# A change to a kernel

A Trainium2 kernel in Tile. Each change is traced through the code before it is run; then its result is given, and at the end why.

## The inputs

From the reference program:

~~~python
D_MODEL = 2048
BATCH = 1
SEQ = 256
DEPTH = 1
NSA_HEADS = 8
NSA_KV_GROUPS = 2
NSA_HPG = NSA_HEADS // NSA_KV_GROUPS
NSA_HEAD_DIM = 128
NSA_WIDTH = NSA_HEADS * NSA_HEAD_DIM
NSA_KV_WIDTH = NSA_KV_GROUPS * NSA_HEAD_DIM
CMP_BLOCK = 32
CMP_STRIDE = 16
CMP_HIDDEN = 256
SEL_BLOCK = 64
SEL_TOP_N = 16
SEL_FORCE = 1000.0
WINDOW = 512
NSA_QBLOCK = 32
GDN_HEADS = 8
GDN_HEAD_DIM = 128
GDN_WIDTH = GDN_HEADS * GDN_HEAD_DIM
CONV_WIDTH = 4
GDN_CHUNK = 64
REL_BUCKETS = 32
REL_MAX_DIST = 128
D_FF = 4 * D_MODEL
NORM_EPS = 1e-6
IN_SPLIT_SIZES = (NSA_WIDTH, 6 * NSA_KV_WIDTH, 3 * NSA_HEADS, 3 * GDN_WIDTH, GDN_WIDTH, GDN_HEADS, GDN_HEADS, 2 * D_MODEL)
IN_COLS = NSA_WIDTH + 6 * NSA_KV_WIDTH + 3 * NSA_HEADS + 3 * GDN_WIDTH + GDN_WIDTH + GDN_HEADS + GDN_HEADS + 2 * D_MODEL
kernel_name = 'hybrid_nsa_gdn_block'
_drawn_inputs = setup_inputs
def setup_inputs(seed: int = 0) -> dict:
    key = jax.random.key(seed)
    k = jax.random.split(key, 21)
    f32 = jnp.float32
    L = DEPTH
    def normal(kk, shape, scale):
        return jax.random.normal(kk, shape, f32) * scale
    cmp_in = CMP_BLOCK * NSA_HEAD_DIM
    dt = jnp.exp(jax.random.uniform(k[12], (L, GDN_HEADS), f32, math.log(1e-3), math.log(1e-1)))
    return {
        'x': normal(k[0], (BATCH, SEQ, D_MODEL), 1.0),
        'rel_table': normal(k[1], (REL_BUCKETS, NSA_HEADS), 0.5),
        'ln1_w': 1.0 + normal(k[2], (L, D_MODEL), 0.02),
        'w_in': normal(k[3], (L, D_MODEL, IN_COLS), D_MODEL ** -0.5),
        'cmp_pe_k': normal(k[4], (L, CMP_BLOCK, NSA_HEAD_DIM), 0.1),
        'cmp_pe_v': normal(k[5], (L, CMP_BLOCK, NSA_HEAD_DIM), 0.1),
        'cmp_w1_k': normal(k[6], (L, cmp_in, CMP_HIDDEN), cmp_in ** -0.5),
        'cmp_w2_k': normal(k[7], (L, CMP_HIDDEN, NSA_HEAD_DIM), CMP_HIDDEN ** -0.5),
        'cmp_w1_v': normal(k[8], (L, cmp_in, CMP_HIDDEN), cmp_in ** -0.5),
        'cmp_w2_v': normal(k[9], (L, CMP_HIDDEN, NSA_HEAD_DIM), CMP_HIDDEN ** -0.5),
        'conv_w': normal(k[10], (L, CONV_WIDTH, 3 * GDN_WIDTH), CONV_WIDTH ** -0.5),
        'a_log': jnp.log(jax.random.uniform(k[11], (L, GDN_HEADS), f32, 1.0, 16.0)),
        'dt_bias': dt + jnp.log(-jnp.expm1(-dt)),
        'gdn_norm_w': 1.0 + normal(k[13], (L, GDN_HEAD_DIM), 0.02),
        'w_pa': normal(k[14], (L, NSA_WIDTH, D_MODEL), NSA_WIDTH ** -0.5),
        'w_pb': normal(k[15], (L, GDN_WIDTH, D_MODEL), GDN_WIDTH ** -0.5),
        'w_o': normal(k[16], (L, D_MODEL, D_MODEL), D_MODEL ** -0.5),
        'ln2_w': 1.0 + normal(k[17], (L, D_MODEL), 0.02),
        'w_up': normal(k[18], (L, D_MODEL, D_FF), D_MODEL ** -0.5),
        'w_down': normal(k[19], (L, D_FF, D_MODEL), D_FF ** -0.5),
        'ln_f_w': 1.0 + normal(k[20], (D_MODEL,), 0.02),
    }
def setup_inputs(seed=0):
    import zlib
    import numpy as np
    out = dict(_drawn_inputs(seed))
    spreads = {}
    factors = {'ln1_w': 4.618,
     'cmp_pe_k': 23.29,
     'cmp_pe_v': 28.456,
     'gdn_norm_w': 8.0,
     'ln2_w': 12.946,
     'ln_f_w': 8.258,
     'rel_table': 3.308}
    for name, (base, spread) in spreads.items():
        noise = np.random.default_rng([zlib.crc32(name.encode()), seed]).standard_normal(out[name].shape)
        drawn = base * np.exp(spread * noise) if base else spread * noise
        out[name] = jnp.asarray(drawn.astype(out[name].dtype))
    for name, factor in factors.items():
        out[name] = (out[name] * factor).astype(out[name].dtype)
    return out
~~~

## The kernel

This version passes the check below.

~~~python
import math
from contextlib import ExitStack
import numpy as np
import concourse.bass as bass
import concourse.tile as tile
from concourse import mybir
import concourse._compat as _compat
def _warn_once_fixed(msg, *args, **kwargs):
    kwargs.pop("level", None)
_compat.warn_once_per_call_stack = _warn_once_fixed
_compat.log.warn_once_per_call_stack = _warn_once_fixed
F32 = mybir.dt.float32
FR = mybir.dt.float32r
BF = mybir.dt.bfloat16
AF = mybir.ActivationFunctionType
OP = mybir.AluOpType
AX = mybir.AxisListType
T = 256
D = 2048
KD = D // 128
H = 8
HD = 128
EPS = 1e-6
NEG = -1e30
NCMP = 15
LOOK = 6
VEC_LN, VEC_CONV, VEC_NORM, VEC_ADT, VEC_PE, VEC_W2 = 0, 48, 144, 145, 161, 225
NVEC = 737
SCALE = HD ** -0.5
class Unit:
    def __init__(self, src, gemm, evac=None, cols=2048, prep=None):
        self.src, self.gemm, self.evac, self.cols, self.prep = src, gemm, evac or {}, cols, prep
def build(tc, xt, lnv, vecs, rel, onehot, win, wsm, wc, wpab, wo, wup, wdn, out):
    nc = tc.nc
    ctx = ExitStack()
    V, S, G, PE = nc.vector, nc.scalar, nc.gpsimd, nc.tensor
    cst = ctx.enter_context(tc.tile_pool(name="cst", bufs=1))
    dram = ctx.enter_context(tc.tile_pool(name="dr", bufs=1, space=bass.MemoryType.DRAM))
    stream = ctx.enter_context(tc.tile_pool(name="stream", bufs=1))
    tmp = ctx.enter_context(tc.tile_pool(name="tmp", bufs=1))
    hold = ctx.enter_context(tc.tile_pool(name="hold", bufs=1))
    psum = ctx.enter_context(tc.tile_pool(name="psum", bufs=1, space=bass.MemoryType.PSUM))
    ctx.enter_context(tc.manual_schedule())
    def sideps(name="sp"):
        return psum.tile([128, 512], F32, name=name, tag="side", bufs=4)
    def gps(name="gp"):
        return psum.tile([128, 512], F32, name=name, tag="gemm", bufs=3)
    def act(o, i, f, **kw):
        return S.activation(o, i, f, **kw)
    raws = {}
    units = []
    blocks = []
    def load_unit(u, q=None):
        un = units[u]
        if u not in raws:
            raws[u] = stream.tile([128, un.cols], F32, name="raw", tag="raw", bufs=3)
        if q is None:
            nc.sync.dma_start(out=raws[u], in_=un.src)
        else:
            w = slice(q * un.cols // 4, (q + 1) * un.cols // 4)
            nc.sync.dma_start(out=raws[u][:, w], in_=un.src[:, w])
    whs, wls = {}, {}
    def split(b):
        u, q = blocks[b]
        w = units[u].cols // 4
        raw = raws[u][:, q * w:(q + 1) * w]
        wh = whs[b] = stream.tile([128, w], FR, name="wh", tag="wh", bufs=LOOK + 1)
        wl = wls[b] = stream.tile([128, w], FR, name="wl", tag="wl", bufs=LOOK + 1)
        act(wh, raw, AF.Copy)
        V.tensor_tensor(wl, raw, wh.bitcast(F32), op=OP.subtract)
    lnt = cst.tile([128, 3, KD], F32, name="lnt")
    nc.scalar.dma_start(out=lnt, in_=lnv)
    xT = hold.tile([128, KD, T], F32, name="xT", tag="o32")
    ln1, ln2, lnf = lnt[:, 0], lnt[:, 1], lnt[:, 2]
    xs = hold.tile([128, KD, 2 * T], FR, name="xs", tag="xs")
    vec = cst.tile([128, NVEC], F32, name="vec")
    ident = cst.tile([128, 128], F32, name="ident")
    identb = cst.tile([128, 128], BF, name="identb")
    ones = cst.tile([128, 128], F32, name="ones")
    tri = cst.tile([128, 128], F32, name="tri")
    strict = cst.tile([128, 128], F32, name="strict")
    maskneg = cst.tile([128, 128], BF, name="maskneg")
    lmask = cst.tile([128, 3, 128], F32, name="lmask")
    id16 = cst.tile([16, 16, 16], F32, name="id16")
    sel = cst.tile([60, 30], F32, name="sel")
    half = cst.tile([128, 2], F32, name="half")
    mhalf = cst.tile([128, 2], F32, name="mhalf")
    cpad = [cst.tile([128, 260], F32, name=f"cpad{i}") for i in range(3)]
    pcs = [cst.tile([128, 2, 128], F32, name=f"pc{i}") for i in range(2)]
    kall = cst.tile([128, 2, 527], F32, name="kall")
    vall = cst.tile([128, 2, 2, 2, 128], F32, name="vall")
    vcp = cst.tile([128, 2, 128], F32, name="vcp")
    tabl = cst.tile([33, 8], F32, name="tabl")
    zs = cst.tile([128, T], F32, name="zs")
    R = cst.tile([128, T], F32, name="R")
    R2 = R
    sqs = cst.tile([128, T], F32, name="sqs")
    gb = cst.tile([128, 2, 40], F32, name="gb")
    gg = cst.tile([128, 2, 8], F32, name="gg")
    eG = cst.tile([128, 8], F32, name="eG")
    neG = cst.tile([128, 8], F32, name="neG")
    eR = cst.tile([128, 8], F32, name="eR")
    tvec = dram.tile([8, 512], F32, name="tvec")
    tskew = dram.tile([128, 8, 512], F32, name="tskew")
    ldr = [dram.tile([128, 2, 128], F32, name=f"ldr{i}") for i in range(3)]
    zdr = [dram.tile([128, 2, 128], F32, name=f"zdr{i}") for i in range(3)]
    G.memset(half, 0.5)
    def consts_pool():
        G.memset(ones, 1.0)
        G.memset(zs, 0.0)
        G.memset(mhalf, -0.5)
        G.affine_select(ident, ones, pattern=[[1, 128]], compare_op=OP.is_equal, fill=0.0, base=0,
                        channel_multiplier=-1)
        G.affine_select(tri, ones, pattern=[[1, 128]], compare_op=OP.is_ge, fill=0.0, base=0,
                        channel_multiplier=-1)
        G.affine_select(strict, ones, pattern=[[-1, 128]], compare_op=OP.is_gt, fill=0.0, base=0,
                        channel_multiplier=1)
        G.affine_select(maskneg, zs[:, :128], pattern=[[1, 128]], compare_op=OP.is_ge, fill=NEG, base=0,
                        channel_multiplier=-1)
        G.affine_select(id16, ones[:16, :].rearrange("p (a b) -> p a b", a=8)[:, 0:1, :].to_broadcast([16, 16, 16]),
                        pattern=[[1, 16], [-1, 16]], compare_op=OP.is_equal, fill=0.0, base=0,
                        channel_multiplier=0)
        G.tensor_copy(identb, ident)
        G.memset(lmask, 0.0)
        for b in range(4):
            G.memset(lmask[32 * b:32 * b + 16, 0, 32 * b + 16:32 * b + 32], -1.0)
        for b in range(2):
            G.memset(lmask[64 * b:64 * b + 32, 1, 64 * b + 32:64 * b + 64], -1.0)
        G.memset(lmask[0:64, 2, 64:128], -1.0)
        for c in cpad:
            G.memset(c[:, 0:4], 0.0)
        for p in pcs:
            G.memset(p, 0.0)
        G.tensor_tensor(sel, ident[:60, 0:30], ident[:60, 30:60], op=OP.add)
    def row_stat(sq, dst, power):
        ps = sideps()
        for c in range(2):
            PE.matmul(ps[:, c * 128:(c + 1) * 128], sq[:, c * 128:(c + 1) * 128], ones, start=True, stop=True)
        col = tmp.tile([128, 2], F32, name="rc", tag="rc", bufs=2)
        V.tensor_scalar(col, ps[:, 0:256:128], 1.0 / D, EPS, op0=OP.mult, op1=OP.add)
        if power == -0.5:
            G.tensor_tensor(col, col, mhalf, op=OP.pow)
            yield
        else:
            V.reciprocal(col, col)
        dg = tmp.tile([128, 2, 128], F32, name="dg", tag="dg", bufs=1)
        for c in range(2):
            V.tensor_scalar(dg[:, c], ident, col[:, c:c + 1], None, op0=OP.mult)
        yield
        ps = sideps()
        PE.matmul(ps[:, :T], ones, dg.rearrange("p c t -> p (c t)"), start=True, stop=True)
        act(dst, ps[:, :T], AF.Copy)
    tasks = []
    def spawn(gen):
        tasks.append(gen)
    def start(gen):
        tasks.append(gen)
        advance(gen)
    def advance(g):
        try:
            next(g)
        except StopIteration:
            tasks.remove(g)
    def step_tasks():
        cnt["step"] += 1
        for g in list(tasks):
            advance(g)
    def mm3(ps, wh, wl, rhs, M, first, last):
        for j, r in enumerate(rhs):
            PE.matmul(ps[:M, :], wh[:, j * M:(j + 1) * M], r, start=(first and j == 0), stop=False)
            PE.matmul(ps[:M, :T], wl[:, j * M:(j + 1) * M], r[:, :T], start=False, stop=(last and j == 3))
    def dense(rhs, M=128, nq=4, tag=None):
        st = {}
        def gemm(q, wh, wl):
            if q % nq == 0:
                st["ps"] = gps() if tag is None else psum.tile([128, 512], F32, name="gp", tag=tag, bufs=1)
            mm3(st["ps"], wh, wl, [rhs(4 * q + j) for j in range(4)], M, q % nq == 0, q % nq == nq - 1)
            return st["ps"]
        return gemm
    def xsr(k):
        return xs[:, k, :]
    def psum_add(ps, M=128):
        a = tmp.tile([128, T], F32, name="a", tag="a", bufs=2)
        act(a[:M], ps[:M, T:2 * T], AF.Copy)
        t = tmp.tile([128, T], F32, name="t", tag="t", bufs=2)
        V.tensor_tensor(t[:M], ps[:M, :T], a[:M], op=OP.add)
        return t
    pool_a2 = tc.alloc_tile_pool(name="pa2", bufs=1)
    pool_a1 = tc.alloc_tile_pool(name="pa1", bufs=1)
    PG1 = {0: 6, .5: 8, 1: 12, 2: 6, 3: 1}
    PG2 = {0: 4, 1: 6, 1.5: 2, 2: 4, 3: 2, 4: 1}
    def page(shape, dt=F32, name="pg", kb=1):
        return pool_a1.tile(shape, dt, name=name, tag=f"g{int(2 * kb)}", bufs=PG1[kb])
    def pagea(shape, dt=F32, name="pg", kb=1):
        return pool_a2.tile(shape, dt, name=name, tag=f"a{int(2 * kb)}", bufs=PG2[kb])
    osp = {}
    th = {}
    pp = {}
    gk, gv, gz, qt, kc, vraw = {}, {}, {}, {}, {}, {}
    cnt = {"cp": 0, "pc": 0, "at": 0, "step": 0, "last": -9}
    done = set()
    def ev_gdn(h, which):
        def ev(ps):
            t = psum_add(ps)
            cp = cpad[cnt["cp"] % 3]
            cnt["cp"] += 1
            V.tensor_tensor(cp[:, 3:259], t, R, op=OP.mult)
            yield
            cw = vec[:, VEC_CONV:VEC_CONV + 96].rearrange("p (u j) -> p u j", j=4)[:, which * 8 + h, :]
            y = page([128, T], name="y")
            act(y, cp[:, 0:T], AF.Copy, scale=cw[:, 0:1])
            yield
            for j in range(1, 4):
                V.scalar_tensor_tensor(y, cp[:, j:j + T], cw[:, j:j + 1], y, op0=OP.mult, op1=OP.add)
            yield
            e = page([128, T], name="e")
            act(e, y, AF.Tanh)
            yield
            if which == 2:
                o = gv[h] = page([128, T], name="gv")
            else:
                if h not in gk:
                    gk[h] = page([128, 2, T], name="gkq", kb=2)
                o = gk[h][:, 1 - which, :]
            V.scalar_tensor_tensor(o, e, 1.0, y, op0=OP.add, op1=OP.mult)
            if which == 2:
                spawn(gdn(h))
        return ev
    def ev_z(h):
        def ev(ps):
            t = psum_add(ps)
            z = page([128, T], name="z")
            V.scalar_tensor_tensor(z, t, 0.5, R, op0=OP.mult, op1=OP.mult)
            yield
            e = page([128, T], name="ez")
            act(e, z, AF.Tanh)
            yield
            V.scalar_tensor_tensor(z, e, 1.0, z, op0=OP.add, op1=OP.mult)
            gz[h] = z
        return ev
    def ev_small(ps):
        t = psum_add(ps, 40)
        s = page([128, T], name="sm")
        V.tensor_tensor(s[:40], t[:40], R[:40], op=OP.mult)
        yield
        yield from small(s)
    def small(s):
        yield
        ps = sideps()
        for c in range(2):
            PE.transpose(ps[:, c * 40:(c + 1) * 40], s[:40, c * 128:(c + 1) * 128], ident[:40, :40])
        n = page([128, 2, 40], name="smn")
        V.tensor_copy(n.rearrange("p c k -> p (c k)"), ps[:, :80])
        act(gb, n, AF.Tanh, scale=0.5)
        V.tensor_scalar(gb, gb, 0.5, 0.5, op0=OP.mult, op1=OP.add)
        dtb = vec[:, VEC_ADT + 8:VEC_ADT + 16].rearrange("p (o h) -> p o h", o=1).to_broadcast([128, 2, 8])
        nal = page([128, 8], name="nal", kb=0)
        act(nal, vec[:, VEC_ADT:VEC_ADT + 8], AF.Exp)
        V.tensor_scalar(nal, nal, -1.0, None, op0=OP.mult)
        a = page([128, 2, 8], name="sa", kb=0)
        V.tensor_tensor(a, n[:, :, 24:32], dtb, op=OP.add)
        m = page([128, 6, 2, 8], name="sw")
        ab, e, y, dl, ln, ry = (m[:, i] for i in range(6))
        V.tensor_scalar(ab, a, 0.0, None, op0=OP.min)
        V.tensor_scalar(dl, a, 0.0, None, op0=OP.max)
        V.tensor_tensor(ab, ab, dl, op=OP.subtract)
        act(e, ab, AF.Exp)
        V.tensor_scalar(y, e, 1.0, None, op0=OP.add)
        act(ln, y, AF.Ln)
        V.reciprocal(ry, y)
        V.tensor_scalar(y, y, -1.0, None, op0=OP.add)
        V.tensor_tensor(e, e, y, op=OP.subtract)
        V.tensor_tensor(e, e, ry, op=OP.mult)
        V.tensor_tensor(ln, ln, e, op=OP.add)
        V.tensor_tensor(ln, ln, dl, op=OP.add)
        V.tensor_tensor(gg, ln, nal.rearrange("p (o h) -> p o h", o=1).to_broadcast([128, 2, 8]), op=OP.mult)
        yield
        ps = sideps()
        PE.matmul(ps[:, 0:8], tri, gg[:, 1, :], start=True, stop=True)
        PE.matmul(ps[:, 8:16], strict, gg[:, 0, :], start=True, stop=True)
        act(eG, ps[:, 0:8], AF.Exp)
        act(eR, ps[:, 8:16], AF.Exp)
        V.tensor_scalar(neG, eG, -1.0, None, op0=OP.mult)
        done.add("small")
    def gdn(h):
        while "small" not in done:
            yield
        def flat(t):
            return t.rearrange("p c t -> p (c t)")
        kq, vT = gk[h], gv[h]
        e1 = page([128, 2, 128], name="e1")
        for c in range(2):
            G.tensor_scalar(e1[:, c], strict, gg[:, c, h:h + 1], None, op0=OP.mult)
        yield
        pT = sideps("pT")
        for i in range(4):
            PE.transpose(pT[:, i * 128:(i + 1) * 128], kq[:, i // 2, (i % 2) * 128:(i % 2) * 128 + 128], ident)
        sq = page([128, 128], name="sq", kb=.5)
        ss = page([128, 16], name="ss", kb=0)
        for i in range(4):
            act(sq, pT[:, i * 128:(i + 1) * 128], AF.Square, accum_out=ss[:, i:i + 1])
        kn = page([128, 128], name="kn", kb=.5)
        V.tensor_copy(kn, pT[:, 0:128])
        yield
        V.tensor_scalar(ss[:, 4:8], ss[:, 0:4], EPS, None, op0=OP.add)
        V.reciprocal(ss[:, 10:12], ss[:, 4:6])
        V.tensor_tensor(ss[:, 10:12], ss[:, 10:12], gb[:, :, 32 + h], op=OP.mult)
        V.tensor_tensor(ss[:, 12:13], ss[:, 10:11], eR[:, h:h + 1], op=OP.mult)
        V.tensor_scalar(ss[:, 6:8], ss[:, 6:8], HD * EPS, EPS, op0=OP.mult, op1=OP.add)
        G.tensor_tensor(ss[:, 8:10], ss[:, 4:6], half, op=OP.pow)
        G.tensor_scalar(kn, kn, ss[:, 12:13], None, op0=OP.mult)
        pD = sideps("pD")
        PE.matmul(pD[:, :256], identb, maskneg.rearrange("p (o t) -> p o t", o=1).to_broadcast([128, 2, 128]),
                  start=True, stop=False)
        for c in range(2):
            PE.matmul(pD[:, c * 128:(c + 1) * 128], e1[:, c], tri, start=False, stop=(c == 1))
        dec = page([128, 2, 128], name="dec")
        act(flat(dec), pD[:, :256], AF.Exp)
        yield
        pK = sideps("pK")
        for c in range(2):
            PE.matmul(pK[:, c * 256:(c + 1) * 256], kq[:, 0, c * 128:(c + 1) * 128],
                      kq[:, :, c * 128:(c + 1) * 128], start=True, stop=True)
        lq = page([128, 2, 2, 128], name="lq", kb=2)
        for c in range(2):
            V.scalar_tensor_tensor(lq[:, c], pK[:, c * 256:(c + 1) * 256].rearrange("p (a t) -> p a t", a=2),
                                   ss[:, 10 + c:11 + c],
                                   dec[:, c:c + 1, :].to_broadcast([128, 2, 128]), op0=OP.mult, op1=OP.mult)
        ld, zd = ldr[h % 3], zdr[h % 3]
        nc.sync.dma_start(out=ld, in_=lq[:, :, 0, :])
        def diag(t, c):
            return bass.AP(tensor=t.tensor, offset=t.offset + c * 128, ap=[[16 * 256 + 16, 8], [256, 16], [1, 16]])
        fs = page([16, 3, 256], name="fs", kb=3)
        lb, tb, ft = (fs[:, i].rearrange("p (a b) -> p a b", a=16) for i in range(3))
        for c in range(2):
            nc.sync.dma_start(out=lb[c * 8:(c + 1) * 8], in_=diag(ld, c))
        yield
        pV = sideps("pV")
        for c in range(2):
            PE.transpose(pV[:, c * 128:(c + 1) * 128], vT[:, c * 128:(c + 1) * 128], ident)
        vs = page([128, 2, 128], name="vs")
        for c in range(2):
            act(vs[:, c], pV[:, c * 128:(c + 1) * 128], AF.Copy, scale=ss[:, 8 + c:9 + c])
        for _ in range(3):
            yield
        G.tensor_copy(tb, id16)
        for j in range(15):
            n, w = j + 1, 15 - j
            G.tensor_tensor(ft[:, :n, :w], tb[:, :n, j:j + 1].to_broadcast([16, n, w]),
                            lb[:, j:j + 1, j + 1:].to_broadcast([16, n, w]), op=OP.mult)
            G.tensor_tensor(tb[:, :n, j + 1:], tb[:, :n, j + 1:], ft[:, :n, :w], op=OP.subtract)
            if j % 2:
                yield
        yield
        yield
        yield
        for c in range(2):
            nc.sync.dma_start(out=diag(zd, c), in_=tb[c * 8:(c + 1) * 8])
        xt_ = page([128, 2, 128], name="xt")
        nc.sync.dma_start(out=xt_, in_=zd)
        for _ in range(6):
            yield
        lms = []
        for lev in range(3):
            lm = page([128, 2, 128], name="lm")
            G.tensor_tensor(lm, lq[:, :, 0, :], lmask[:, lev:lev + 1, :].to_broadcast([128, 2, 128]), op=OP.mult)
            lms.append(lm)
            if lev == 0:
                pX = sideps("pX")
                for c in range(2):
                    PE.transpose(pX[:, c * 128:(c + 1) * 128], xt_[:, c], ident)
                xm = page([128, 2, 128], name="xm")
                act(flat(xm), pX[:, :256], AF.Copy)
            yield
            pA = sideps("pA")
            for c in range(2):
                PE.matmul(pA[:, c * 128:(c + 1) * 128], lm[:, c], xm[:, c], start=True, stop=True)
            am = page([128, 2, 128], name="am")
            act(flat(am), pA[:, :256], AF.Copy)
            yield
            pB = sideps("pB")
            for c in range(2):
                PE.matmul(pB[:, c * 128:(c + 1) * 128], am[:, c], xt_[:, c], start=True, stop=True)
            if lev < 2:
                for c in range(2):
                    PE.matmul(pB[:, 256 + c * 128:384 + c * 128], xt_[:, c], am[:, c], start=True, stop=True)
                V.tensor_tensor(flat(xm), flat(xm), pB[:, 256:512], op=OP.add)
            V.tensor_tensor(flat(xt_), flat(xt_), pB[:, 0:256], op=OP.add)
        yield
        pv = sideps("pv0")
        PE.matmul(pv[:, :128], xt_[:, 0], vs[:, 0], start=True, stop=True)
        v0 = page([128, 128], name="v0", kb=.5)
        V.tensor_copy(v0, pv[:, :128])
        yield
        po = sideps("po0")
        PE.matmul(po[:, 0:128], kn, v0, start=True, stop=True)
        PE.matmul(po[:, 128:256], lq[:, 0, 1], v0, start=True, stop=True)
        st = page([128, 128], name="st", kb=.5)
        V.tensor_copy(st, po[:, 0:128])
        oo = page([128, 2, 128], name="oo")
        act(oo[:, 0], po[:, 128:256], AF.Copy)
        yield
        pq = sideps("pq")
        for a in range(2):
            PE.matmul(pq[:, a * 128:(a + 1) * 128], kq[:, a, 128:256], st, start=True, stop=True)
        V.scalar_tensor_tensor(vs[:, 1], pq[:, 0:128], neG[:, h:h + 1], vs[:, 1], op0=OP.mult, op1=OP.add)
        act(oo[:, 1], pq[:, 128:256], AF.Copy, scale=eG[:, h:h + 1])
        yield
        pv = sideps("pv1")
        PE.matmul(pv[:, :128], xt_[:, 1], vs[:, 1], start=True, stop=True)
        v1 = page([128, 128], name="v1", kb=.5)
        act(v1, pv[:, :128], AF.Copy)
        yield
        po = sideps("po1")
        PE.matmul(po[:, :128], lq[:, 1, 1], v1, start=True, stop=True)
        V.tensor_tensor(oo[:, 1], po[:, :128], oo[:, 1], op=OP.add)
        yield
        for c in range(2):
            act(sq, oo[:, c], AF.Square, accum_out=ss[:, c:c + 1])
        yield
        V.scalar_tensor_tensor(ss[:, 0:2], ss[:, 0:2], 1.0 / HD, ss[:, 6:8], op0=OP.mult, op1=OP.add)
        G.tensor_tensor(ss[:, 2:4], ss[:, 0:2], mhalf, op=OP.pow)
        for c in range(2):
            G.tensor_scalar(oo[:, c], oo[:, c], ss[:, 2 + c:3 + c], None, op0=OP.mult)
        yield
        yield
        while h not in gz:
            yield
        pO = sideps("pO")
        for c in range(2):
            PE.transpose(pO[:, c * 128:(c + 1) * 128], oo[:, c], ident)
        ob = page([128, T], name="ob")
        V.scalar_tensor_tensor(ob, pO[:, :T], vec[:, VEC_NORM:VEC_NORM + 1], gz[h], op0=OP.mult, op1=OP.mult)
        yield
        o = osp["t"]
        act(o[:, 8 + h, :T], ob, AF.Copy)
        yield
        V.tensor_tensor(o[:, 8 + h, T:], ob, o[:, 8 + h, :T].bitcast(F32), op=OP.subtract)
        done.add(("gdn", h))
    def ev_k(g, w):
        def ev(ps):
            t = psum_add(ps)
            V.tensor_tensor(bass.AP(tensor=kall.tensor, offset=kall[:, g, w * 128:w * 128 + 1].offset,
                                    ap=[kall.ap[0], [271, 2], [1, 128]]),
                            t.rearrange("p (c k) -> p c k", c=2), R.rearrange("p (c k) -> p c k", c=2), op=OP.mult)
            done.add(("k", g, w))
            yield
        return ev
    def ev_v(g, w):
        def ev(ps):
            t = psum_add(ps)
            x = pagea([128, T], name="vx")
            V.tensor_tensor(x, t, R, op=OP.mult)
            yield
            yield
            p = sideps("pvt")
            for c in range(2):
                PE.transpose(p[:, c * 128:(c + 1) * 128], x[:, c * 128:(c + 1) * 128], ident)
            act(vall[:, g, w].rearrange("p c d -> p (c d)"), p[:, :256], AF.Copy)
            done.add(("v", g, w))
        return ev
    def ev_c(kind, g):
        def ev(ps):
            t = psum_add(ps)
            if kind not in kc:
                kc[kind] = pagea([128, 2, T], name="kc", kb=2)
            V.tensor_tensor(kc[kind][:, g], t, R, op=OP.mult)
            yield
        return ev
    cst_ = {}
    def cmp_prep(kind, u):
        def prep():
            s, r0 = divmod(8 * u, 16)
            f = pagea([128, 8, 2, NCMP], name="cf")
            src = kc[kind].rearrange("p g (n r) -> p g n r", r=16)[:, :, s:s + NCMP, r0:r0 + 8]
            pe = vec[:, VEC_PE + 32 * kind + 8 * u:VEC_PE + 32 * kind + 8 * u + 8]
            for g in range(2):
                V.tensor_tensor(f[:, :, g, :], src[:, g].rearrange("p n r -> p r n"),
                                pe.rearrange("p (r o) -> p r o", o=1).to_broadcast([128, 8, NCMP]), op=OP.add)
            yield
            sf = pagea([128, 8, 60], FR, name="sf", kb=2)
            f2 = f.rearrange("p r g n -> p r (g n)")
            act(sf[:, :, 0:30], f2, AF.Copy)
            yield
            V.tensor_tensor(sf[:, :, 30:60], f2, sf[:, :, 0:30].bitcast(F32), op=OP.subtract)
            cst_[kind, u] = sf
        return prep
    def cmp_gemm(kind, u):
        def gemm(q, wh, wl):
            if u == 0 and q == 0:
                cst_["ps"] = psum.tile([128, 512], F32, name="cps", tag="cmp", bufs=1)
            sf, ps = cst_[kind, u], cst_["ps"]
            for j in range(2):
                p = q * 2 + j
                first, last = (u == 0 and p == 0), (u == 3 and p == 7)
                PE.matmul(ps[:60, :T], sf[:, p, :], wh[:, j * T:(j + 1) * T], start=first, stop=False)
                PE.matmul(ps[:60, :T], sf[:, p, :], wl[:, j * T:(j + 1) * T], start=False, stop=last)
            return ps
        return gemm
    def ev_cmp(kind):
        def ev(ps):
            hc = pagea([60, T], name="hc")
            act(hc, ps[:60, :T], AF.Copy)
            yield
            p = sideps("pcs")
            for i in range(2):
                PE.matmul(p[:, 30 * i:30 * i + 30], hc[:, i * 128:(i + 1) * 128], sel, start=True, stop=True)
            w = pagea([128, 4, 60], name="gl")
            x, u, v, y = (w[:, i] for i in range(4))
            V.tensor_copy(x, p[:, :60])
            V.tensor_tensor(u, x, x, op=OP.mult)
            V.tensor_scalar(u, u, 0.044715, 1.0, op0=OP.mult, op1=OP.add)
            V.tensor_tensor(u, u, x, op=OP.mult)
            yield
            act(v, u, AF.Tanh, scale=math.sqrt(2.0 / math.pi))
            if kind:
                yp = pagea([128, 4, 128], name="yp", kb=2)
                G.memset(yp, 0.0)
            yield
            V.scalar_tensor_tensor(y, v, 1.0, x, op0=OP.add, op1=OP.mult)
            w2 = vec[:, VEC_W2 + 256 * kind:VEC_W2 + 256 * kind + 256].rearrange("p (i d) -> p i d", i=2)
            if kind == 0:
                V.tensor_scalar(y, y, 0.5, None, op0=OP.mult)
                yield
                p = sideps("pkc")
                for i in range(2):
                    PE.matmul(p[:, :30], w2[:, i, :], y[:, 30 * i:30 * i + 30], start=(i == 0), stop=(i == 1))
                V.tensor_copy(kall[:, :, 256:271], p[:, :30].rearrange("p (g n) -> p g n", g=2))
            else:
                V.tensor_scalar(yp[:, :, 0:NCMP], y.rearrange("p (a n) -> p a n", a=4), 0.5, None, op0=OP.mult)
                yield
                p = sideps("pvc")
                for g in range(2):
                    for i in range(2):
                        PE.matmul(p[:, g * 128:(g + 1) * 128], yp[:, 2 * i + g, :], w2[:, i, :],
                                  start=(i == 0), stop=(i == 1))
                act(vcp.rearrange("p g d -> p (g d)"), p[:, :256], AF.Copy)
            done.add(("cmp", kind))
        return ev
    def bias_table():
        G.memset(tabl[32:33, :], NEG)
        nc.sync.dma_start(out=tabl[:32, :], in_=rel)
        oh = pagea([33, 512], name="oh", kb=2)
        nc.sync.dma_start(out=oh, in_=onehot)
        yield
        yield
        p = sideps("pbt")
        PE.matmul(p[:8, :], tabl, oh, start=True, stop=True)
        tv = pagea([8, 512], name="tv", kb=2)
        V.tensor_copy(tv, p[:8, :])
        nc.sync.dma_start(out=tvec, in_=tv)
        for i in range(4):
            big = pagea([128, 2, 512], name="big", kb=4)
            nc.sync.dma_start(out=big, in_=bass.AP(tensor=tvec.tensor, offset=tvec.offset + i * 1024,
                                                   ap=[[0, 128], [512, 2], [1, 512]]))
            nc.sync.dma_start(out=tskew[:, 2 * i:2 * i + 2, :], in_=big)
            yield
        done.add("bias")
    def ev_q(h):
        def ev(ps):
            t = psum_add(ps)
            q = pagea([128, T], name="q")
            V.scalar_tensor_tensor(q, t, SCALE, R, op0=OP.mult, op1=OP.mult)
            yield
            yield from attn(h, q)
        return ev
    def attn(h, q):
        g = h // 4
        need = [("cmp", 0), ("cmp", 1), "bias", "small"] + [("k", g, w) for w in range(2)] + \
               [("v", g, w) for w in range(2)]
        while cnt["at"] >= 2 or cnt["step"] - cnt["last"] < 5 or any(n not in done for n in need):
            yield
        cnt["at"] += 1
        cnt["last"] = cnt["step"]
        tb = pagea([128, 384], name="tb", kb=1.5)
        nc.sync.dma_start(out=tb, in_=bass.AP(tensor=tskew.tensor, offset=tskew.offset + h * 512 + 127,
                                              ap=[[8 * 512 - 1, 128], [1, 384]]))
        yield
        yield
        pA, pB, pC = sideps("sA"), sideps("sB"), sideps("sC")
        PE.matmul(pA[:, :271], q[:, 0:128], kall[:, g, 0:271], start=True, stop=True)
        PE.matmul(pB[:, :271], q[:, 128:256], kall[:, g, 0:271], start=True, stop=True)
        PE.matmul(pC[:, :256], q[:, 128:256], kall[:, g, 271:527], start=True, stop=True)
        s = pagea([128, 2, 384], name="s", kb=3)
        pc = pcs[cnt["pc"] % 2]
        cnt["pc"] += 1
        for i, (p, b) in enumerate(((pA, 128), (pB, 0), (pC, 128))):
            V.tensor_tensor(s[:, :, i * 128:(i + 1) * 128], p[:, :256].rearrange("p (w k) -> p w k", w=2),
                            tb[:, b:b + 128].rearrange("p (o k) -> p o k", o=1).to_broadcast([128, 2, 128]),
                            op=OP.add)
        V.tensor_tensor(pc[:, 0, :NCMP], pA[:, 256:271], tb[:, 159:384:16], op=OP.add)
        V.tensor_tensor(pc[:, 1, :NCMP], pB[:, 256:271], tb[:, 31:256:16], op=OP.add)
        mx = pagea([128, 18], name="mx", kb=0)
        V.tensor_reduce(mx[:, 0:2], s[:, :, 0:128], axis=AX.X, op=OP.max)
        V.tensor_reduce(mx[:, 2:4], s[:, :, 128:384], axis=AX.X, op=OP.max)
        V.tensor_reduce(mx[:, 4:6], pc[:, :, :NCMP], axis=AX.X, op=OP.max)
        V.tensor_scalar(mx[:, 6:12], mx[:, 0:6], -1.0, 1e29, op0=OP.mult, op1=OP.min)
        views = [s[:, 0, 0:128], s[:, 1, 0:128], s[:, 0, 128:384], s[:, 1, 128:384], pc[:, 0, :NCMP],
                 pc[:, 1, :NCMP]]
        yield
        for i, v in enumerate(views):
            act(v, v, AF.Exp, bias=mx[:, 6 + i:7 + i], accum_out=mx[:, 12 + i:13 + i])
        yield
        yield
        yield
        V.tensor_scalar(mx[:, 12:18], mx[:, 12:18], 1e-30, None, op0=OP.max)
        V.reciprocal(mx[:, 0:6], mx[:, 12:18])
        V.tensor_tensor(mx[:, 0:4].rearrange("p (c w) -> p c w", c=2),
                        mx[:, 0:4].rearrange("p (c w) -> p c w", c=2), gb[:, :, 3 * h + 1:3 * h + 3], op=OP.mult)
        V.tensor_tensor(mx[:, 4:6], mx[:, 4:6], gb[:, :, 3 * h], op=OP.mult)
        for i, v in enumerate(views):
            V.tensor_scalar(v, v, mx[:, i:i + 1], None, op0=OP.mult)
        yield
        yield
        pt = pagea([128, 2, 512], name="pt", kb=4)
        for w in range(2):
            p = sideps("pPT")
            for i in range(3):
                PE.transpose(p[:, i * 128:(i + 1) * 128], s[:, w, i * 128:(i + 1) * 128], ident)
            PE.transpose(p[:, 384:512], pc[:, w, :], ident)
            if w:
                V.tensor_copy(pt[:, w], p)
            else:
                act(pt[:, w], p, AF.Copy)
        yield
        yield
        po = sideps("pAo")
        PE.matmul(po[:, :T], vcp[:, g], pt[:, :, 384:512], start=True, stop=False)
        for w in range(2):
            PE.matmul(po[:, :T], vall[:, g, w, 0], pt[:, w, 0:256], start=False, stop=False)
            PE.matmul(po[:, 128:T], vall[:, g, w, 1], pt[:, w, 256:384], start=False, stop=(w == 1))
        o = osp["t"]
        act(o[:, h, :T], po[:, :T], AF.Copy)
        V.tensor_tensor(o[:, h, T:], po[:, :T], o[:, h, :T].bitcast(F32), op=OP.subtract)
        done.add(("attn", h))
        cnt["at"] -= 1
    NTH = 16
    def ev_merge(br, dm):
        def ev(ps):
            t = psum_add(ps)
            V.tensor_tensor(t, t, R, op=OP.mult)
            yield
            x = th[br, dm] = pp["th"].tile([128, T], F32, name="th", tag="th", bufs=NTH)
            act(x, t, AF.Tanh, scale=0.5)
        return ev
    mt = {}
    def ev_pab(dm, hf):
        def ev(ps):
            t = psum_add(ps)
            x = th[hf, dm]
            V.scalar_tensor_tensor(x, x, 1.0, t, op0=OP.add, op1=OP.mult)
            if not hf:
                yield
            else:
                y = th[0, dm]
                V.tensor_tensor(x, x, y, op=OP.add)
                yield
                act(mt["m"][:, dm, :T], x, AF.Copy, scale=0.5)
                yield
                V.scalar_tensor_tensor(mt["m"][:, dm, T:], x, 0.5, mt["m"][:, dm, :T].bitcast(F32),
                                       op0=OP.mult, op1=OP.subtract)
        return ev
    def ev_wo(dm):
        def ev(ps):
            a = tmp.tile([128, T], F32, name="a", tag="a", bufs=2)
            act(a, ps[:, T:], AF.Copy)
            x2 = mt["x"][:, dm, :]
            V.tensor_tensor(a, a, x2, op=OP.add)
            V.tensor_tensor(x2, ps[:, :T], a, op=OP.add)
            yield
            act(mt["xs2"][:, dm, :T], x2, AF.Copy, scale=ln2[:, dm:dm + 1])
            V.scalar_tensor_tensor(mt["xs2"][:, dm, T:], x2, ln2[:, dm:dm + 1],
                                   mt["xs2"][:, dm, :T].bitcast(F32), op0=OP.mult, op1=OP.subtract)
            if dm == 0:
                G.tensor_tensor(sqs, x2, x2, op=OP.mult)
            else:
                q = tmp.tile([128, T], F32, name="q2", tag="q2", bufs=2)
                G.tensor_tensor(q, x2, x2, op=OP.mult)
                G.tensor_tensor(sqs, sqs, q, op=OP.add)
            if dm == 15:
                spawn(stat2())
        return ev
    def stat2():
        yield
        yield from row_stat(sqs, R2, -1)
    def ev_up(f):
        def ev(ps):
            t = psum_add(ps)
            V.scalar_tensor_tensor(t, t, 0.0, t, op0=OP.max, op1=OP.mult)
            yield
            hh = mt["h"][f // 16]
            act(hh[:, f % 16, :T], t, AF.Copy)
            V.tensor_tensor(hh[:, f % 16, T:], t, hh[:, f % 16, :T].bitcast(F32), op=OP.subtract)
        return ev
    def dn_units(f, dm):
        st = {}
        def gemm(j):
            def g(q, wh, wl):
                if j == 0 and q == 0:
                    st["ps"] = gps()
                mm3(st["ps"], wh, wl, [mt["h"][j][:, 4 * q + i, :] for i in range(4)], 128, j == 0 and q == 0,
                    j == 1 and q == 3)
                return st["ps"]
            return g
        u = 32 * f + 2 * dm
        return [Unit(wdn[u], gemm(0)), Unit(wdn[u + 1], gemm(1), {3: ev_dn(f, dm)})]
    def ev_dn(f, dm):
        def ev(ps):
            t = psum_add(ps)
            V.tensor_tensor(t, t, R2, op=OP.mult)
            x2 = mt["x"][:, dm, :]
            V.tensor_tensor(x2, x2, t, op=OP.add)
            yield
            if f == 1:
                if dm == 0:
                    G.tensor_tensor(sqs, x2, x2, op=OP.mult)
                else:
                    q = tmp.tile([128, T], F32, name="q2", tag="q2", bufs=2)
                    G.tensor_tensor(q, x2, x2, op=OP.mult)
                    G.tensor_tensor(sqs, sqs, q, op=OP.add)
        return ev
    WQ, WKV, WG, WZ, WM = 0, 8, 20, 44, 52
    def U(i, ev):
        return Unit(win[i], dense(xsr), {3: ev})
    def gu(h, which):
        return U(WG + which * 8 + h, ev_gdn(h, which))
    zu = [U(WZ + h, ev_z(h)) for h in range(H)]
    sm = Unit(wsm, dense(xsr, 40), {3: ev_small}, cols=640)
    kcu = [U(WKV + g, ev_c(0, g)) for g in range(2)]
    vcu = [U(WKV + 2 + g, ev_c(1, g)) for g in range(2)]
    ksu = {(g, w): U(WKV + 4 + 4 * w + g, ev_k(g, w)) for g in range(2) for w in range(2)}
    vsu = {(g, w): U(WKV + 6 + 4 * w + g, ev_v(g, w)) for g in range(2) for w in range(2)}
    qu = [U(WQ + h, ev_q(h)) for h in range(H)]
    cu = {(k, u): Unit(wc[4 * k + u], cmp_gemm(k, u), {3: ev_cmp(k)} if u == 3 else None, prep=cmp_prep(k, u))
          for k in range(2) for u in range(4)}
    mu = [[U(WM + 16 * br + dm, ev_merge(br, dm)) for br in range(2)] for dm in range(KD)]
    pu = [Unit(wpab[dm], dense(lambda k: osp["t"][:, k, :], nq=2), {1: ev_pab(dm, 0), 3: ev_pab(dm, 1)})
          for dm in range(KD)]
    g3 = [[gu(h, 1), gu(h, 0), gu(h, 2)] for h in range(H)]
    seq = []
    seq += g3[0] + [sm, kcu[0]]
    seq += g3[1] + [kcu[1], vcu[0]]
    seq += g3[2] + [vcu[1], zu[0]]
    seq += g3[3] + [ksu[0, 0], zu[1]]
    seq += g3[4] + [vsu[0, 0], zu[2]]
    seq += g3[5] + [ksu[0, 1], zu[3]]
    seq += g3[6] + [vsu[0, 1], zu[4]]
    seq += g3[7] + [ksu[1, 0], zu[5], cu[0, 0], ksu[1, 1], cu[0, 1], vsu[1, 0], cu[0, 2], vsu[1, 1], cu[0, 3], zu[6]]
    seq += [cu[1, 0], zu[7], cu[1, 1], qu[0], cu[1, 2], qu[1], cu[1, 3]] + qu[2:]
    nM = len(seq)
    NPRE = 8
    for dm in range(NPRE):
        seq += mu[dm]
    nA = len(seq)
    for dm in range(KD):
        seq.append(pu[dm])
        if dm + NPRE < KD:
            seq += mu[dm + NPRE]
    nB = len(seq)
    for dm in range(KD):
        seq.append(Unit(wo[dm], dense(lambda k: mt["m"][:, k, :]), {3: ev_wo(dm)}))
    for f in range(2):
        for t in range(32):
            seq.append(Unit(wup[32 * f + t], dense(lambda k: mt["xs2"][:, k, :]), {3: ev_up(t)}))
        for dm in range(KD):
            seq += dn_units(f, dm)
    units.extend(seq)
    NI = 3
    blocks += [(u, q) for q in range(4) for u in range(NI)]
    u = NI
    while u < len(units):
        n = 2 if units[u].prep else 1
        blocks += [(u + j, q) for q in range(4) for j in range(n)]
        u += n
    units[2].gemm = dense(xsr, tag="cmp")
    sq4 = {}
    def x_split(c):
        for k in range(4 * c, 4 * c + 4):
            act(xs[:, k, :T], xT[:, k, :], AF.Copy, scale=ln1[:, k:k + 1])
            V.scalar_tensor_tensor(xs[:, k, T:], xT[:, k, :], ln1[:, k:k + 1], xs[:, k, :T].bitcast(F32),
                                   op0=OP.mult, op1=OP.subtract)
    def x_square(c):
        x4 = xT[:, 4 * c:4 * c + 4, :]
        if c < 2:
            s2 = page([128, 2, T], name="s2", kb=2)
            s4 = pagea([128, 4, T], name="s4", kb=4)
            G.tensor_tensor(s4, x4, x4, op=OP.mult)
            G.tensor_tensor(s2, s4[:, 0:2], s4[:, 2:4], op=OP.add)
            if c == 0:
                G.tensor_tensor(sqs, s2[:, 0], s2[:, 1], op=OP.add)
            else:
                G.tensor_tensor(sqs, sqs, s2[:, 0], op=OP.add)
                G.tensor_tensor(sqs, sqs, s2[:, 1], op=OP.add)
        else:
            s4 = pagea([128, 4, T], name="s4", kb=4)
            act(s4, x4, AF.Square)
            q = page([128, T], name="q1")
            V.tensor_reduce(q, s4.rearrange("p k t -> p t k"), axis=AX.X, op=OP.add)
            V.tensor_tensor(sqs, sqs, q, op=OP.add)
    for c in range(4):
        for u in range(NI):
            load_unit(u, c)
            if u == 0:
                for k in range(4 * c, 4 * c + 4, 2 if c == 0 else 4):
                    e = k + (2 if c == 0 else 4)
                    nc.sync.dma_start(out=xT[:, k:e, :], in_=xt[:, k:e, :])
    nc.sync.dma_start(out=vec, in_=vecs)
    consts_pool()
    def split_at(b):
        if b >= len(blocks):
            return
        split(b)
        if b < 4 * NI and b % NI == 0:
            x_split(b // NI)
        if b < 4 * NI and b % NI == NI - 1:
            x_square(b // NI)
        if b == 4 * NI - 1:
            spawn(stat1())
    act(eG[:, 0:2], half, AF.Tanh)
    for b in range(LOOK):
        split_at(b)
    for i in range(3):
        nc.gpsimd.dma_start(out=zdr[i].rearrange("p c t -> p (c t)"), in_=zs)
    def stat1():
        V.tensor_scalar(vec[:, VEC_CONV:VEC_CONV + 96], vec[:, VEC_CONV:VEC_CONV + 96], 0.5, None, op0=OP.mult)
        yield from row_stat(sqs, R, -0.5)
        osp["t"] = hold.tile([128, KD, 2 * T], FR, name="osp", tag="o32")
        spawn(bias_table())
        done.add("R")
    pend = []
    pool_b = None
    clock = 0.0
    loaded = NI
    for b, (u, q) in enumerate(blocks):
        if b == 4 * nM + 1:
            while not all(("gdn", h) in done for h in range(H)):
                print("gdn late")
                step_tasks()
            pool_a1.release()
            pp["th"] = tc.alloc_tile_pool(name="thp", bufs=1, side="right")
        if b == 4 * nA:
            while tasks:
                print("attn late")
                step_tasks()
            pool_a2.release()
            pool_b = tc.alloc_tile_pool(name="pb", bufs=1)
            mt["m"] = pool_b.tile([128, KD, 2 * T], FR, name="m", tag="m32")
        if b == 4 * nB:
            mt["xs2"] = hold.tile([128, KD, 2 * T], FR, name="xs2", tag="xs")
        if b == 4 * (nB + 16):
            mt["h"] = [hold.tile([128, KD, 2 * T], FR, name="hA", tag="o32"),
                       pool_b.tile([128, KD, 2 * T], FR, name="hB", tag="m32")]
        while loaded < len(units) and 4 * loaded < b + LOOK + 6:
            load_unit(loaded)
            loaded += 1
        if "R" in done:
            for f, ps in pend:
                start(f(ps))
            pend = []
        if b == 4 * nB:
            pp["th"].release()
            pool_x = tc.alloc_tile_pool(name="px", bufs=1, side="right")
            mt["x"] = pool_x.tile([128, KD, T], F32, name="x2")
            for c in range(4):
                nc.gpsimd.dma_start(out=mt["x"][:, 4 * c:4 * c + 4, :], in_=xt[:, 4 * c:4 * c + 4, :])
        split_at(b + LOOK)
        if b + 10 < len(blocks):
            un = units[blocks[b + 10][0]]
            if un.prep and blocks[b + 10][1] == 0:
                spawn(un.prep())
        un = units[u]
        ps = un.gemm(q, whs.pop(b), wls.pop(b))
        if q in un.evac:
            pend.append((un.evac[q], ps))
        clock += 0.44 if un.prep else 1.3
        if clock >= 1.2:
            clock = 0.0
            step_tasks()
    for f, ps in pend:
        start(f(ps))
    while tasks:
        step_tasks()
    for _ in row_stat(sqs, R, -0.5):
        pass
    x2 = mt["x"]
    for dm in range(KD):
        V.scalar_tensor_tensor(x2[:, dm, :], x2[:, dm, :], lnf[:, dm:dm + 1], R, op0=OP.mult, op1=OP.mult)
        if dm % 4 == 3:
            nc.sync.dma_start(out=out[:, dm - 3:dm + 1, :], in_=x2[:, dm - 3:dm + 1, :])
    pool_x.release()
    pool_b.release()
    ctx.close()
def _bucket_onehot():
    d = 255 - np.arange(512)
    n = np.maximum(d, 0)
    nf = np.maximum(n, 1).astype(np.float32)
    large = 16 + (np.log(nf / np.float32(16)) / np.float32(math.log(8)) * np.float32(16)).astype(np.int32)
    large = np.minimum(large, 31)
    b = np.where(n < 16, n, large)
    oh = np.zeros((33, 512), np.float32)
    oh[b[d >= 0], np.nonzero(d >= 0)[0]] = 1.0
    oh[32, d < 0] = 1.0
    return oh
def _units(w):
    k, n = w.shape
    return np.ascontiguousarray(w.reshape(k // 128, 128, n // 128, 128).transpose(2, 1, 0, 3)).reshape(
        n // 128, 128, k)
def _layout(inp):
    f = {k: np.asarray(v) for k, v in inp.items()}
    w_in = f["w_in"][0]
    a = {}
    a["xt"] = np.ascontiguousarray(f["x"][0].T.reshape(KD, 128, T).transpose(1, 0, 2))
    ln = np.stack([f["ln1_w"][0], f["ln2_w"][0], f["ln_f_w"]])
    a["lnv"] = np.ascontiguousarray(ln.reshape(3, KD, 128).transpose(2, 0, 1))
    v = np.zeros((128, NVEC), np.float32)
    v[:, VEC_CONV:VEC_CONV + 96] = f["conv_w"][0].reshape(4, 24, 128).transpose(2, 1, 0).reshape(128, 96)
    v[:, VEC_NORM] = f["gdn_norm_w"][0]
    v[:, VEC_ADT:VEC_ADT + 8] = f["a_log"][0][None]
    v[:, VEC_ADT + 8:VEC_ADT + 16] = f["dt_bias"][0][None]
    for i, s in enumerate("kv"):
        v[:, VEC_PE + 32 * i:VEC_PE + 32 * i + 32] = f["cmp_pe_" + s][0].T
        v[:, VEC_W2 + 256 * i:VEC_W2 + 256 * i + 256] = \
            f["cmp_w2_" + s][0].reshape(2, 128, 128).transpose(1, 0, 2).reshape(128, 256)
    a["vecs"] = v
    a["rel"] = np.ascontiguousarray(f["rel_table"])
    a["onehot"] = _bucket_onehot()
    big = np.concatenate([w_in[:, 0:2560], w_in[:, 2584:6680], w_in[:, 6696:10792]], axis=1)
    a["win"] = _units(big)
    s = np.concatenate([w_in[:, 2560:2584], w_in[:, 6680:6696]], axis=1)
    a["wsm"] = np.ascontiguousarray(s.reshape(KD, 128, 40).transpose(1, 0, 2)).reshape(128, 640)
    a["wc"] = np.concatenate([
        np.ascontiguousarray(f["cmp_w1_" + s][0].reshape(4, 8, 128, 256).transpose(0, 2, 1, 3)).reshape(4, 128, 2048)
        for s in "kv"])
    a["wpab"] = _units(np.concatenate([f["w_pa"][0], f["w_pb"][0]], axis=0))
    a["wo"] = _units(f["w_o"][0])
    a["wup"] = _units(f["w_up"][0])
    wd = _units(f["w_down"][0])
    a["wdn"] = np.ascontiguousarray(wd.reshape(KD, 128, 2, 2, 2048).transpose(2, 0, 3, 1, 4)).reshape(64, 128, 2048)
    return a
_NAMES = ["xt", "lnv", "vecs", "rel", "onehot", "win", "wsm", "wc", "wpab", "wo", "wup", "wdn"]
def kernel(**inputs):
    import concourse.bacc as _bacc
    from concourse.bass_utils import run_bass_kernel_spmd as _run
    arrays = _layout(inputs)
    nc = _bacc.Bacc("TRN2", target_bir_lowering=False, num_devices=1)
    args = [nc.dram_tensor(f"in_{n}_dram", arrays[n].shape, mybir.dt.from_np(arrays[n].dtype),
                           kind="ExternalInput").ap() for n in _NAMES]
    args.append(nc.dram_tensor("out_dram", (128, KD, T), F32, kind="ExternalOutput").ap())
    with tile.TileContext(nc) as tc:
        build(tc, *args)
    r = _run(nc, [{f"in_{n}_dram": arrays[n] for n in _NAMES}], core_ids=[0])
    got = np.asarray(r.results[0]["out_dram"])
    return np.ascontiguousarray(got.transpose(1, 0, 2).reshape(D, T).T)[None]
~~~

## The check

Each version is built for the chip and then run in the instruction-level simulator with its race detector on. The run must end, and the outputs must be finite and agree with the reference within bounds. A version can fail by a data race, a semaphore race, a deadlock, NaN or inf, wrong values, a read of memory that it has not written, or a refusal by the build. The simulator fills memory that was never written with NaN and refuses most reads of bytes that still belong to an earlier tile. Tile gives a tile its slot at its first write; tiles of one tag take their slots in the order in which the code first writes them, while other ready work may be reordered; a deadlock over slots is found when the kernel is built.

## Change 1, to the kernel above

~~~diff
--- before.py
+++ after.py
@@ -24,6 +24,7 @@
 NEG = -1e30
 NCMP = 15
 LOOK = 6
+NRAW = 6
 VEC_LN, VEC_CONV, VEC_NORM, VEC_ADT, VEC_PE, VEC_W2 = 0, 48, 144, 145, 161, 225
 NVEC = 737
 SCALE = HD ** -0.5
@@ -50,20 +51,18 @@
     raws = {}
     units = []
     blocks = []
-    def load_unit(u, q=None):
+    def load(u, q, n=2):
         un = units[u]
-        if u not in raws:
-            raws[u] = stream.tile([128, un.cols], F32, name="raw", tag="raw", bufs=3)
-        if q is None:
-            nc.sync.dma_start(out=raws[u], in_=un.src)
-        else:
-            w = slice(q * un.cols // 4, (q + 1) * un.cols // 4)
-            nc.sync.dma_start(out=raws[u][:, w], in_=un.src[:, w])
+        w = un.cols // 4
+        if q % 2 == 0:
+            raws[u, q // 2] = stream.tile([128, 2 * w], F32, name="raw", tag="raw", bufs=NRAW)
+        o = (q % 2) * w
+        nc.sync.dma_start(out=raws[u, q // 2][:, o:o + n * w], in_=un.src[:, q * w:(q + n) * w])
     whs, wls = {}, {}
     def split(b):
         u, q = blocks[b]
         w = units[u].cols // 4
-        raw = raws[u][:, q * w:(q + 1) * w]
+        raw = raws[u, q // 2][:, (q % 2) * w:(q % 2) * w + w]
         wh = whs[b] = stream.tile([128, w], FR, name="wh", tag="wh", bufs=LOOK + 1)
         wl = wls[b] = stream.tile([128, w], FR, name="wl", tag="wl", bufs=LOOK + 1)
         act(wh, raw, AF.Copy)
@@ -799,7 +798,7 @@
             V.tensor_tensor(sqs, sqs, q, op=OP.add)
     for c in range(4):
         for u in range(NI):
-            load_unit(u, c)
+            load(u, c, 1)
             if u == 0:
                 for k in range(4 * c, 4 * c + 4, 2 if c == 0 else 4):
                     e = k + (2 if c == 0 else 4)
@@ -814,8 +813,6 @@
             x_split(b // NI)
         if b < 4 * NI and b % NI == NI - 1:
             x_square(b // NI)
-        if b == 4 * NI - 1:
-            spawn(stat1())
     act(eG[:, 0:2], half, AF.Tanh)
     for b in range(LOOK):
         split_at(b)
@@ -830,7 +827,11 @@
     pend = []
     pool_b = None
     clock = 0.0
-    loaded = NI
+    loaded = 0
+    halves = [(u, q) for u, q in blocks if q % 2 == 0]
+    at = {x: b for b, x in enumerate(blocks)}
+    lastq = [at[u, q + 1] for u, q in halves]
+    halves = [x for x in halves if x[0] >= NI]
     for b, (u, q) in enumerate(blocks):
         if b == 4 * nM + 1:
             while not all(("gdn", h) in done for h in range(H)):
@@ -850,8 +851,8 @@
         if b == 4 * (nB + 16):
             mt["h"] = [hold.tile([128, KD, 2 * T], FR, name="hA", tag="o32"),
                        pool_b.tile([128, KD, 2 * T], FR, name="hB", tag="m32")]
-        while loaded < len(units) and 4 * loaded < b + LOOK + 6:
-            load_unit(loaded)
+        while loaded < len(halves) and lastq[max(0, loaded + 2 * NI - NRAW)] < b + LOOK:
+            load(*halves[loaded])
             loaded += 1
         if "R" in done:
             for f, ps in pend:
@@ -870,6 +871,8 @@
                 spawn(un.prep())
         un = units[u]
         ps = un.gemm(q, whs.pop(b), wls.pop(b))
+        if b == 4 * NI - 2:
+            spawn(stat1())
         if q in un.evac:
             pend.append((un.evac[q], ps))
         clock += 0.44 if un.prep else 1.3
~~~

### Trace

1. The hunks, in order.
- `NRAW = 6`: new constant.
- `load_unit` becomes `load(u, q, n=2)`: tag "raw" tiles shrink from [128, cols] with bufs=3 to [128, cols/2] with bufs=6, keyed `raws[u, q // 2]`.
- `split` reads `raws[u, q // 2]` at `(q % 2) * w`.
- The prologue calls `load(u, c, 1)`.
- `spawn(stat1())` leaves `split_at`.
- `halves`, `at`, `lastq` are added and `loaded = 0`.
- The load loop gets a new condition.
- `spawn(stat1())` enters the main loop at `b == 4 * NI - 2`, after the gemm. It touches `vec`, `sqs`, `R`, tag "o32", PSUM tags "side", "gemm", "cmp", and `pend`.

2. Space. Old: 3 × 2048 × 4 = 24576 bytes per partition. New: 6 × 1024 × 4 = 24576 bytes. Equal.

3. Indices. With w = 512, `load(u, 0)` writes columns 0:1024 from source 0:1024, and `load(u, 2)` writes 0:1024 from source 1024:2048. `split` for q = 3 reads `raws[u, 1][:, 512:1024]`, source 1536:2048. For `sm`, w = 160, the tile is [128, 320], and q = 2 takes source 320:640. The operands are fp32 DRAM to fp32 SBUF on the sync queue with no cast. All ranges lie inside their tiles.

4. Prologue. c = 0 creates (0,0), (1,0), (2,0) and writes 0:512. c = 1 fills 512:1024 of the same tiles. c = 2 and c = 3 do this for (u,1). That is six tiles in six slots, each fully written before its splits, and no write needs a release.

5. Load timing. Blocks 0..11 are `(u, q)` with b = 3q + u. The full `halves` list starts (0,0), (1,0), (2,0), (0,2), (1,2), (2,2), so `lastq` starts 3, 4, 5, 9, 10, 11. `lastq` is built before the filter, and 2·NI − NRAW = 0. Filtered half `loaded` is raw tile number loaded + 6 and consults `lastq[loaded]`, the last split of the tile six places earlier. Is that split already emitted? At the load loop of trip b, splits 0..b+5 are emitted (0..5 in the prologue, `split_at(b + LOOK)` later in each trip). The condition `lastq < b + 6` says exactly that. Tiles are released in creation order, so a slot is free by emitted work. No load waits on a later instruction.

6. Is each half created before its split? A missing key would raise in the build.
- b = 0: lastq 3, 4, 5 < 6 load (3,0), (3,2), (4,0).
- (4,2) needs 9 < b+6, b = 4. (5,0) loads at b = 5 and (5,2) at b = 6.
- Unit 3 is blocks 12..15, first split at b = 6. Unit 5 is blocks 20..23, split from b = 14.
- Steady state: half j (full index) starts at block 2j, split at trip 2j − 6. It loads when 2(j−6)+1 < b+6, b ≥ 2j − 16, ten trips early.

7. Paired units. Each `cu` unit pairs with the next: blocks (u,0), (u+1,0), (u,1), (u+1,1), and so on. From base B the halves first appear at B, B+1, B+4, B+5 and end at B+2, B+3, B+6, B+7, so `lastq` still increases. For the half at B+4 (index j+2, B = 2j), the tile six back is j−4, ending at most at 2(j−4)+3 = B−5. It loads by b = B−10 and is split at b = B−2. At the end, `loaded` < len(filtered halves) indexes inside `lastq`, and the last halves load ten trips early. Every split finds a loaded tile.

8. The move of `stat1`. Before, `split_at(11)` ran at b = 5. Now the spawn is at b = 10. `clock` gains 1.3 per trip, so `step_tasks` runs each trip.
- b = 10: `vec` halving, two matmuls, `tensor_scalar`, pow, yield.
- b = 11: `dg`, yield.
- b = 12: matmul, `act(dst...)` writes `R`, `osp["t"]` is created, `bias_table` is spawned, "R" is done.
- `x_square(3)` was emitted at b = 5, so `sqs` is complete before `row_stat` reads it.

9. PSUM slots under the delayed evacuation. Evacuations wait in `pend` until "R" is done, so they start at b = 13. Unit 0 (b = 0) and unit 1 (b = 1) take two "gemm" slots. Unit 2 uses "cmp". Unit 3 at b = 12 takes the third slot, which is free. At b = 13 the flush emits `psum_add` for units 0, 1, 2, the only readers of those banks. Unit 4 allocates at b = 16, after unit 0's evacuation was emitted at b = 13. No matmul waits on a release that is emitted later. In the old code, evacuations came at b = 10, 11, 12, so the margin falls to three trips and stays positive.

10. Three evacuations started in one trip. Tags "a" and "t" have bufs=2. Each `ev_gdn` emits `psum_add` and the `cp` multiply, the last reader of `t`, before its first yield. The third `a` and `t` therefore wait only on emitted readers. `cpad` indices are 0, 1, 2, all distinct. Unit 3 (`sm`) ends at b = 15 and uses no `cpad`. Unit 5 next writes `cpad[0]` at b = 24, long after its readers at b = 13 and 14.

11. `page` slots with the three generators in lockstep. kb=1 has 12 slots. Live tiles are three `y`, three `e` and `gv`, seven in all, and `q1` was read earlier. Trips: `act(y)` at b = 13, the scalar ops at 14, `e` at 15, the final op at 16. The order is which = 1, 0, 2, so `gk[0]` is created by which = 1 and filled by which = 0 before which = 2 spawns `gdn(0)` in the same step. `gdn` also waits for "small". The halved conv weights are written at b = 10 and first read at b = 13.

12. `R`, `osp` and `bias_table`. Every reader of `R` goes through `pend`, after b = 12. Tag "o32" passes from `xT` to `osp` at the first write of `osp`, far after the `x_split` and `x_square` reads at b ≤ 5. `bias_table` starts at b = 13 and puts its DMAs on the sync queue among raw loads. The `tv` DMA waits on a matmul and copy emitted just before it. Those need no later sync DMA, since all gemm inputs were loaded earlier in emission order. Its `big` tiles (kb=4, one slot) follow `s4`, whose readers are long emitted. "bias" is done near b = 19, well before `attn`. Arithmetic is unchanged, and semaphores remain Tile's.

13. Weighing. No fault was found in space, indices, slot order or first writes. The riskiest new access is the raw load into a reused slot, closed by `lastq[max(0, loaded + 2 * NI - NRAW)] < b + LOOK`. Next is the "gemm" reuse at b = 16, closed by the flush at b = 13. The forecast is a pass.

Verdict before the run: it passes the check (chance of passing: 90 in 100).

### Result

The version passed the check.

## Why change 1 passed

A near version deadlocked:

~~~text
DeadlockException: Deadlock detected!
Tile raw_958 (needed by I-959, InstDMACopy from kernel.py::60) is waiting for a slot of tag 'raw' (without tag= or offset=, a tile's tag is its name) of pool 'stream' (bufs=6); all of that tag's slots are held by raw_729, raw_763, raw_803, raw_847, raw_886, raw_927.
If the tiles on a line above must be live at the same time, raise bufs= for their tag or give some of them another tag.
  line 949, in kernel: with tile.TileContext(nc) as tc:
~~~

From that version to this one:

~~~diff
--- before.py
+++ after.py
@@ -25,5 +25,5 @@
 NCMP = 15
 LOOK = 6
-AHEAD = 20
+NRAW = 6
 VEC_LN, VEC_CONV, VEC_NORM, VEC_ADT, VEC_PE, VEC_W2 = 0, 48, 144, 145, 161, 225
 NVEC = 737
@@ -56,5 +56,5 @@
         w = un.cols // 4
         if q % 2 == 0:
-            raws[u, q // 2] = stream.tile([128, 2 * w], F32, name="raw", tag="raw", bufs=6)
+            raws[u, q // 2] = stream.tile([128, 2 * w], F32, name="raw", tag="raw", bufs=NRAW)
         o = (q % 2) * w
         nc.sync.dma_start(out=raws[u, q // 2][:, o:o + n * w], in_=un.src[:, q * w:(q + n) * w])
@@ -829,5 +829,8 @@
     clock = 0.0
     loaded = 0
-    halves = [(b, u, q) for b, (u, q) in enumerate(blocks) if q % 2 == 0 and u >= NI]
+    halves = [(u, q) for u, q in blocks if q % 2 == 0]
+    at = {x: b for b, x in enumerate(blocks)}
+    lastq = [at[u, q + 1] for u, q in halves]
+    halves = [x for x in halves if x[0] >= NI]
     for b, (u, q) in enumerate(blocks):
         if b == 4 * nM + 1:
@@ -849,6 +852,6 @@
             mt["h"] = [hold.tile([128, KD, 2 * T], FR, name="hA", tag="o32"),
                        pool_b.tile([128, KD, 2 * T], FR, name="hB", tag="m32")]
-        while loaded < len(halves) and halves[loaded][0] < b + AHEAD:
-            load(*halves[loaded][1:])
+        while loaded < len(halves) and lastq[max(0, loaded + 2 * NI - NRAW)] < b + LOOK:
+            load(*halves[loaded])
             loaded += 1
         if "R" in done:
~~~

The place most likely to break was the reuse of the six "raw" slots. The deciding rule is in the code: a half is loaded only when `lastq[max(0, loaded + 2 * NI - NRAW)] < b + LOOK`. At that point the last `split` of the tile six places back has already been emitted, so no load waits on an instruction written after it. For unpaired units, half j starts at block 2j. The tile it replaces ends at block 2j − 11, which is split in trip 2j − 17, and the load follows in trip 2j − 16.

The near version used `halves[loaded][0] < b + AHEAD` with `AHEAD = 20`. That emits the load in trip 2j − 19, two trips before the split that frees its slot. The message states the result: raw_958 waits while six tiles hold all slots of 'raw' (bufs=6).

The message does not name the rest of the cycle. The holders' ids lie 34 to 44 apart, which likely means steady state rather than the prologue. What the freeing split in turn waited on is not shown; a later `nc.sync` DMA of `gdn` behind the stalled load is one possibility.

In the original kernel `4 * loaded < b + LOOK + 6` gave this order for unpaired units from L = 6 on: unit L loads at trip 4L − 11, and unit L − 3's last split is emitted at trip 4L − 15. Chip behaviour: not run.

The trace in hindsight. Step 5 decided it, and the trip numbers of steps 6 to 10 recount correctly. Two statements are false, and neither changes the outcome.
- Step 11, "seven in all": `ev_small` starts at b = 16 and writes `page([128, T], name="sm")` before the final ops, so eight of the 12 slots are live.
- Step 12, "Every reader of `R` goes through `pend`": the closing `V.scalar_tensor_tensor(x2[:, dm, :], ..., R, ...)` reads it directly, after the last `row_stat` rewrites it.

The pass settles, for the build and the simulator, the "gemm" reuse at b = 16 after the flush at b = 13.

To carry over. When a prefetch into a tag with fixed `bufs` is retimed or resized, compute the trip in which each load is emitted and the trip in which the last reader of the tile `bufs` places earlier is emitted. Check that the reader comes first, or that nothing the reader waits for stands behind the load, including for prologue tiles and interleaved blocks.
